# A change to a kernel

A Trainium2 kernel in Tile for eight cores. Each change is traced through the code before it is run; then its result is given, and at the end why.

## The inputs

From the reference program:

~~~python
D_MODEL = 2048
BATCH = 1
SEQ = 256
DEPTH = 1
D_CONV = 512
N_CONV_GROUPS = 4
D_ATT = 1024
N_HEADS = 8
HEAD_DIM = 128
D_CFM = 512
N_CFM_GROUPS = 4
D_MIX = D_CONV + D_ATT + D_CFM
D_IN = 3 * D_CONV + 3 * D_ATT + 2 * D_CFM
SHORT_CONV_W = 3
CFM_CONV_W = 31
MOBA_BLOCK = 256
MOBA_TOPK = 3
Q_CHUNK = 64
N_GROUPS = 4
EXPERTS_PER_GROUP = 8
N_EXPERTS = N_GROUPS * EXPERTS_PER_GROUP
TOPK_IN_GROUP = 2
D_EXPERT = 512
ROW_BLOCK = 128
EPS = 1e-6
NEG = -1e30
kernel_name = 'hymba_parallel_conv_moba_conformer_hmoe'
_drawn_inputs = setup_float32
def setup_float32(seed: int = 0) -> dict:
    key = jax.random.key(0)
    ks = jax.random.split(key, 20)
    L, D = DEPTH, D_MODEL
    def nrm(k, shape, scale):
        return jax.random.normal(k, shape, jnp.float32) * scale
    return {
        'x': nrm(ks[0], (BATCH, SEQ, D), 1.0),
        'norm1_g': 1.0 + nrm(ks[1], (L, D), 0.01),
        'w_in': nrm(ks[2], (L, D, D_IN), D ** -0.5),
        'conv_a_w': nrm(ks[3], (L, SHORT_CONV_W, D_CONV), SHORT_CONV_W ** -0.5),
        'conv_c_w': nrm(ks[4], (L, CFM_CONV_W, D_CFM), CFM_CONV_W ** -0.5),
        'conv_c_b': nrm(ks[5], (L, D_CFM), 0.01),
        'ln_c_g': 1.0 + nrm(ks[6], (L, D_CFM), 0.01),
        'ln_c_b': nrm(ks[7], (L, D_CFM), 0.01),
        'w_out': nrm(ks[8], (L, D_MIX, D), D_MIX ** -0.5),
        'norm2_g': 1.0 + nrm(ks[9], (L, D), 0.01),
        'router_g_w': nrm(ks[10], (L, D, N_GROUPS), D ** -0.5),
        'router_g_b': nrm(ks[11], (L, N_GROUPS), 0.01),
        'router_e_w': nrm(ks[12], (L, D, N_EXPERTS), D ** -0.5),
        'router_e_b': nrm(ks[13], (L, N_EXPERTS), 0.01),
        'w_gate': nrm(ks[14], (L, N_EXPERTS, D, D_EXPERT), D ** -0.5),
        'w_up': nrm(ks[15], (L, N_EXPERTS, D, D_EXPERT), D ** -0.5),
        'w_down': nrm(ks[16], (L, N_EXPERTS, D_EXPERT, D), D_EXPERT ** -0.5),
        'final_g': 1.0 + nrm(ks[17], (D,), 0.01),
    }
def setup_float32(seed=0):
    import zlib
    import numpy as np
    out = dict(_drawn_inputs(seed))
    spreads = {}
    factors = {'norm1_g': 2.909,
     'conv_c_b': 3.441,
     'ln_c_g': 14.004,
     'ln_c_b': 49.054,
     'norm2_g': 3.218,
     'router_g_b': 8.883,
     'router_e_b': 19.693,
     'final_g': 180.779}
    for name, (base, spread) in spreads.items():
        noise = np.random.default_rng([zlib.crc32(name.encode()), seed]).standard_normal(out[name].shape)
        drawn = base * np.exp(spread * noise) if base else spread * noise
        out[name] = __import__('jax').numpy.asarray(drawn.astype(out[name].dtype))
    for name, factor in factors.items():
        out[name] = (out[name] * factor).astype(out[name].dtype)
    return out
def setup_inputs():
    return {k: jnp.asarray(v).astype(jnp.bfloat16) for k, v in setup_float32(0).items()}
~~~

## The kernel

This version passes the check below. Parts that the changes do not touch are left out, as marked.

~~~python
import ml_dtypes
import numpy as np
import concourse.bass as bass
from concourse import mybir
from concourse.libnrt import PhysicalAddress, get_dma_mask_from_physical, logical_to_physical_core_id
BF = mybir.dt.bfloat16
F16 = mybir.dt.float16
F32 = mybir.dt.float32
ALU = mybir.AluOpType
ACTF = mybir.ActivationFunctionType
AX = mybir.AxisListType
AXES = ("core_a", "core_b", "hbm")
EPS = 1e-6
C = 64
C0 = 64
NE = 4
NB = 3
def input_shard_spec():
    return {
        "conv_a_w": (None, None, AXES),
        "conv_c_w": (None, None, AXES),
        "conv_c_b": (None, AXES),
# ... lines 23 to 30 left out
    }
def _core_of_rank(arm, rank):
    phys = logical_to_physical_core_id(arm.logical - arm.logical % 8 + rank, arm.node_id_4)
    return PhysicalAddress.from_phys(phys), get_dma_mask_from_physical(arm.pa.phys, phys)
def _consts(nc):
    p = np.arange(128)
    ident = (p[:, None] == p[None, :]).astype(np.float32)
# ... lines 38 to 42 left out
    iota = np.broadcast_to(np.arange(1, C + 1, dtype=np.float32), (128, C))
    first = np.where(iota <= C0, iota, -1000.0)
# ... lines 45 to 47 left out
    own = np.zeros((8, 128, 2, 32), np.float32)
# ... lines 49 to 52 left out
    own = own.reshape(8 * 128, 64).astype(ml_dtypes.bfloat16)
# ... lines 54 to 60 left out
        nc.inline_tensor(own, name="ktab_own"),
        nc.inline_tensor(slope.reshape(1024, 1), name="ktab_slope"),
    )
def kernel(tc, ins, outs):
# ... lines 65 to 67 left out
    sy, act, dve, pool_e, pe = nc.sync, nc.scalar, nc.vector, nc.gpsimd, nc.tensor
    stream = []
    def load(out_ap, in_ap, depth=5):
        i = sy.dma_start(out=out_ap, in_=in_ap)
        if len(stream) >= depth:
            tc.add_manual_dep(
                i.ins,
                stream[-depth].ins.name,
                mybir.DependencyInfo(mybir.DependencyClass.Sync, mybir.DependencyReason.DATA),
                reason="stream depth",
            )
        stream.append(i)
# ... lines 80 to 82 left out
    ):
        st_lg = cst.tile([128, 2, 37], F32, name="lg")
        xn_all = cst.tile([128, 2, 8, 256], BF, name="xn_all")
        identb = cst.tile([128, 128], BF, name="identb")
        tabb = cst.tile([128, 128 + 64 + 2 * C], BF, name="tabb")
        tabf = cst.tile([128, 256], F32, name="tabf")
        own = cst.tile([128, 2, 32], BF, name="own")
        slope = cst.tile([128, 1], F32, name="slope")
        gT2 = cst.tile([128, 16], F32, name="gT2")
        rbias = cst.tile([128, 36], BF, name="rbias")
        tri, sel, iota, iota_all = tabb[:, 0:128], tabb[:, 128:192], tabb[:, 192 : 192 + C], tabb[:, 192 + C : 192 + 2 * C]
        identf, grpf = tabf[:, 0:128], tabf[:, 128:256]
        gf = cst.tile([128, 512], BF, name="gf")
        onesb = cst.tile([128, 128], BF, name="onesb")
        onesf = cst.tile([128, 128], F32, name="onesf")
        act.dma_start(out=identb[:], in_=tab_i[:])
        x_sb = wp.tile([128, 2, 2048], BF, name="x_sb", tag="Xg0")
# ... lines 100 to 105 left out
        epst = cst.tile([128, 1], F32, name="epst")
        act.preload_act_table_set("natural_log_exp_and_others")
        pool_e.memset(epst[:], EPS)
        pool_e.memset(onesb[:], 1.0)
        def rsqrt(dst, src, scale, part=slice(0, 128)):
            act.activation(dst, src, ACTF.Ln, bias=epst[part], scale=scale)
            act.activation(dst, dst, ACTF.Exp, scale=-0.5)
        pool_e.memset(onesf[:], 1.0)
        def load_expert(e, slot):
# ... lines 115 to 118 left out
            for q in range(4):
                g = wp.tile([128, 4, 2, 512], BF, name="wgu", tag=f"{slot}g{q}")
# ... lines 121 to 125 left out
            for q in range(4):
                d = wp.tile([128, 4, 512], BF, name="wd", tag=f"{slot}d{q}")
# ... lines 128 to 134 left out
        with tc.sbuf_pool(name="pa", bufs=1) as pa, tc.psum_pool(name="psd", bufs=1) as pd, tc.psum_pool(name="psa", bufs=7) as psp:
            def bank():
                return psp.tile([128, 512], F32, name="bk", tag="bk")
            def bankb():
                return psp.tile([128, 1024], BF, name="bkb", tag="bk")
            ln_src = pa.tile([1, 512], F32, name="ln_src")
            ln_dst = pa.tile([8, 512], F32, name="ln_dst")
            ac_src = pa.tile([128, 2, 256], BF, name="ac_src")
            ac_dst = pa.tile([128, 8, 2, 256], BF, name="ac_dst")
            yb_src = pa.tile([128, 256], F16, name="yb_src")
            yb_dst = pa.tile([128, 8, 256], F16, name="yb_dst")
            st_src = pa.tile([128, 2, 37], F32, name="st_src")
            st_dst = pa.tile([128, 8, 2, 37], F32, name="st_dst")
            xn_src = pa.tile([128, 2, 256], BF, name="xn_src")
# ... lines 149 to 155 left out
            gv = pa.tile([16, 128], BF, name="gv")
            act.dma_start(out=gv[:], in_=ins["norm1_g"][0].rearrange("(k p) -> k p", p=128))
            win = ins["w_in"][0].rearrange("(k p) c -> p k c", p=128)
            w12 = wp.tile([128, 16, 256], BF, name="w12", tag="Xg3")
            wq = wp.tile([128, 16, 128], BF, name="wq", tag="Xd0")
            wk = wp.tile([128, 16, 128], BF, name="wk", tag="Xd1")
            wv = wp.tile([128, 16, 128], BF, name="wv", tag="Xd2")
            wb = wp.tile([128, 16, 64], BF, name="wb", tag="Xd3")
# ... lines 164 to 183 left out
            cw = pa.tile([31, 128], BF, name="cw")
# ... lines 185 to 187 left out
            cvec = pa.tile([128, 3], BF, name="cvec")
# ... lines 189 to 191 left out
            rw = pa.tile([128, 2, 36], BF, name="rw")
# ... lines 193 to 196 left out
            g2l = pa.tile([128, 18], BF, name="g2l")
# ... lines 198 to 202 left out
            gT = pa.tile([128, 16], F32, name="gT")
            cwT = pa.tile([128, 31], F32, name="cwT")
            cvf = pa.tile([128, 5], F32, name="cvf")
            R = pa.tile([128, 256], F32, name="R")
            hi = wp.tile([128, 16, 256], BF, name="hi", tag="Xg1")
            lo = wp.tile([128, 16, 256], BF, name="lo", tag="Xg2")
            scr = wp.tile([128, 2048], BF, name="scr", tag="Bd3")
            scr2 = wp.tile([128, 2048], BF, name="scr2", tag="Bd2")
            bias = pa.tile([128, 2, 256], F32, name="bias")
            g2f = pa.tile([128, 2], F32, name="g2f")
            rwg = pa.tile([128, 2, 36], F32, name="rwg")
            xl = pa.tile([128, 2, 256], BF, name="xl")
            xl_flat = xl[:].rearrange("p a b -> p (a b)")
            wac = pa.tile([128, 8, 256], BF, name="wac")
            wyb = pa.tile([128, 8, 256], BF, name="wyb")
# ... lines 218 to 223 left out
            def fpa(name, w=256):
                return pa.tile([128, w], F32, name=name)
            ms = tc.manual_schedule(engines={mybir.EngineType.PE, mybir.EngineType.Activation, mybir.EngineType.DVE, mybir.EngineType.Pool})
            ms.__enter__()
            cbuf = wp.tile([128, 4, 256], F32, name="cbuf", tag="Bd1")
            zbuf = wp.tile([128, 1024], F32, name="zbuf", tag="Bd0")
            zp, dr = zbuf[:, 0:286], zbuf[:, 512:768]
            pT = pa.tile([128, 2, 256], F32, name="pT")
# ... lines 232 to 244 left out
            dps = pd.tile([128, 512], F32, name="dps")
            def warm(n):
                for _ in range(n):
                    pe.matmul(dps[:, 0:128], onesb[:], onesb[:], start=True, stop=True)
            def warm512(n):
                for _ in range(n):
                    pe.matmul(dps[:], onesb[:], xl_flat, start=True, stop=True)
# ... lines 252 to 255 left out
            p1 = bank()
            def xpose(k):
                xt = bankb()
                for c in range(2):
                    pe.transpose(xt[:, c * 128 : c * 128 + 128], x_sb[:, c, 128 * k : 128 * k + 128], identb[:])
                act.activation(hi[:, k], xt[:, 0:256], ACTF.Copy, scale=gT[:, k : k + 1])
                dve.scalar_tensor_tensor(lo[:, k], xt[:, 0:256], gT[:, k : k + 1], hi[:, k], ALU.mult, ALU.subtract)
            def pstep(ps, w, k, mcols=128):
                pe.matmul(ps[0:mcols, 0:256], w[:, k], hi[:, k], start=(k == 0), stop=False)
                pe.matmul(ps[0:mcols, 0:256], w[:, k], lo[:, k], start=False, stop=(k == 15))
            LAG = 12
# ... lines 267 to 271 left out
            ss = pa.tile([128, 2], F32, name="ss")
            rstd = pa.tile([128, 2], F32, name="rstd")
            rstdq = pa.tile([128, 2], F32, name="rstdq")
# ... lines 275 to 307 left out
            v = pa.tile([128, 2, 128], F32, name="v")
            sc = [bank(), bank()]
            def value(c):
                pv = bank()
                for k in range(16):
                    pe.matmul(pv[:, 0:128], hi[:, k, 128 * c : 128 * c + 128], wv[:, k], start=(k == 0), stop=False)
                    pe.matmul(pv[:, 0:128], lo[:, k, 128 * c : 128 * c + 128], wv[:, k], start=False, stop=(k == 15))
                return pv
# ... lines 316 to 318 left out
            sm = pa.tile([128, 2, 256], F32, name="sm")
            mx = pa.tile([128, 2, 3], F32, name="mx")
            ND = 21
# ... lines 322 to 362 left out
            p3 = bank()
            def bstep(k):
                pe.matmul(p3[0:64, 0:256], wb[:, k], hi[:, k], start=(k == 0), stop=(k == 15))
                pe.matmul(p3[64:128, 0:256], wb[:, k], lo[:, k], start=(k == 0), stop=(k == 15))
# ... lines 367 to 405 left out
            act.copy(ac_src[hp, 0], yac[hp])
            act.copy(ac_src[lo64, 0], yac[lo64])
            act.preload_act_table_set("natural_log_exp_and_others")
            dve.tensor_tensor(ac_src[hp, 1], yac[hp], ac_src[hp, 0], ALU.subtract)
# ... lines 410 to 414 left out
            xnT = pa.tile([128, 2, 256], F32, name="xnT")
            for m in range(2):
                for r in range(8):
                    pe.matmul(xps[m][:, 0:256], wyb[:, r, 128 * m : 128 * m + 128], yb_dst[:, r], start=False, stop=False, skip_group_check=True)
            warm512(22)
            for m in range(2):
                for r in range(8):
                    for hl in range(2):
                        pe.matmul(xps[m][:, 0:256], wac[:, r, 128 * m : 128 * m + 128], ac_dst[:, r, hl], start=False, stop=(r == 7 and hl == 1), skip_group_check=True)
                if m == 0:
                    act.copy(xnT[:, m], xps[m][:, 0:256])
                else:
                    dve.tensor_copy(xnT[:, m, 0:128], xps[m][:, 0:128])
                    act.copy(xnT[:, m, 128:256], xps[m][:, 128:256])
            xp = [bank(), bank()]
            for c in range(2):
                rp = bank()
                for m in range(2):
                    pe.matmul(rp[:, 0:36], xnT[:, m, 128 * c : 128 * c + 128], rwg[:, m], start=(m == 0), stop=(m == 1))
# ... lines 434 to 442 left out
            warm512(28)
            dve.tensor_reduce(st_lg[:], st_dst[:].rearrange("p r c f -> p c f r"), AX.X, ALU.add)
            ms.__exit__(None, None, None)
            cc_ctx.__exit__(None, None, None)
        with (
            tc.sbuf_pool(name="pb", bufs=1) as pb,
            tc.psum_pool(name="psf", bufs=1) as psf,
            tc.psum_pool(name="psb", bufs=6) as psp,
        ):
            def bank():
                return psp.tile([128, 512], F32, name="bk", tag="bk")
            def bankb():
                return psp.tile([128, 1024], BF, name="bkb", tag="bk")
            eX = load_expert(2, "X")
            eC = load_expert(3, "A")
            experts = [eA, eB, eX, eC]
            lg = st_lg
            rstd2 = cst.tile([128, 2], F32, name="rstd2")
            rsqrt(rstd2[:], lg[:, :, 36], 1.0 / 2048)
            for c in range(2):
                dve.scalar_tensor_tensor(lg[:, c, 0:36], lg[:, c, 0:36], rstd2[:, c : c + 1], rbias[:], ALU.mult, ALU.add)
            gm = cst.tile([128, 2, 1], F32, name="gm")
            dve.tensor_reduce(gm[:], lg[:, :, 0:4], AX.X, ALU.max)
            eg = cst.tile([128, 2, 4], F32, name="eg")
            dve.tensor_tensor(eg[:], lg[:, :, 0:4], gm[:].to_broadcast([128, 2, 4]), ALU.subtract)
            pen = cst.tile([128, 2, 4], F32, name="pen")
            dve.tensor_scalar(pen[:], eg[:], 0.0, -1e30, ALU.is_lt, ALU.mult)
            act.activation(eg[:], eg[:], ACTF.Exp)
            le = cst.tile([128, 2, 32], F32, name="le")
            mx8 = cst.tile([128, 2, 8], F32, name="mx8")
            for c in range(2):
                dve.tensor_tensor(
                    le[:, c].rearrange("p (g e) -> p g e", g=4),
                    lg[:, c, 4:36].rearrange("p (g e) -> p g e", g=4),
                    pen[:, c, :, None].to_broadcast([128, 4, 8]),
                    ALU.add,
                )
                dve.max(mx8[:, c], le[:, c])
            lel = cst.tile([128, 2, NE], F32, name="lel")
            dve.tensor_copy(lel[:], le[:, :, bass.ds(pid_dve * NE, NE)])
            m1 = cst.tile([128, 2, NE], F32, name="m1")
            m2 = cst.tile([128, 2, NE], F32, name="m2")
            A = cst.tile([128, 2, NE], F32, name="A")
            Ab = cst.tile([128, 2, NE], BF, name="Ab")
            G = cst.tile([128, 2, NE], F32, name="G")
            bc = [128, 2, NE]
            dve.tensor_tensor(m1[:], lel[:], mx8[:, :, 0:1].to_broadcast(bc), ALU.is_equal)
            dve.tensor_tensor(m2[:], lel[:], mx8[:, :, 1:2].to_broadcast(bc), ALU.is_equal)
            dve.tensor_tensor(m2[:], m2[:], m1[:], ALU.is_gt)
            dve.tensor_tensor(Ab[:], m1[:], m2[:], ALU.add)
            dve.tensor_tensor(A[:], m1[:], m2[:], ALU.add)
            pp = bank()
            pe.matmul(pp[:, 0:NE], tri, Ab[:, 0], start=True, stop=True)
            pe.matmul(pp[:, NE : 2 * NE], onesb[:], Ab[:, 0], start=True, stop=False)
            pe.matmul(pp[:, NE : 2 * NE], tri, Ab[:, 1], start=False, stop=True)
            pos = cst.tile([128, 2, NE], F32, name="pos")
            dve.scalar_tensor_tensor(
                pos[:].rearrange("p c e -> p (c e)"), pp[:, 0 : 2 * NE], 1.0, A[:].rearrange("p c e -> p (c e)"), ALU.add, ALU.mult
            )
            P = pb.tile([128, 2, NE, C], BF, name="P")
            GPd = pb.tile([128, 2, NE, 2, C], BF, name="GPd")
            for c in range(2):
                for e in range(NE):
                    (pool_e if c and e > 1 else dve).tensor_scalar(P[:, c, e], iota, pos[:, c, e : e + 1], rstd2[:, c : c + 1], ALU.is_equal, ALU.mult)
            pg = cst.tile([128, 2, 1], F32, name="pg")
            dve.tensor_reduce(pg[:], eg[:], AX.X, ALU.add)
            e2 = cst.tile([128, 2, 1], F32, name="e2")
            dve.tensor_tensor(e2[:], mx8[:, :, 1:2], mx8[:, :, 0:1], ALU.subtract)
            act.activation(e2[:], e2[:], ACTF.Exp)
            gg = cst.tile([128, 2, 2], F32, name="gg")
            dve.scalar_tensor_tensor(gg[:, :, 0:1], e2[:], 1.0, pg[:], ALU.add, ALU.mult)
            dve.reciprocal(gg[:, :, 0:1], gg[:, :, 0:1])
            dve.tensor_tensor(gg[:, :, 1:2], gg[:, :, 0:1], e2[:], ALU.mult)
            dve.tensor_tensor(m1[:], m1[:], gg[:, :, 0:1].to_broadcast(bc), ALU.mult)
            dve.tensor_tensor(m2[:], m2[:], gg[:, :, 1:2].to_broadcast(bc), ALU.mult)
            dve.tensor_tensor(G[:], m1[:], m2[:], ALU.add)
            pe.matmul(pp[:, 2 * NE : 3 * NE], onesb[:], Ab[:, 0], start=True, stop=False)
            pe.matmul(pp[:, 2 * NE : 3 * NE], onesb[:], Ab[:, 1], start=False, stop=True)
            cmax = cst.tile([128, 1], F32, name="cmax")
            cint = cst.tile([128, 1], mybir.dt.int32, name="cint")
            pos_x = cst.tile([128, 2, NB, NE], F32, name="pos_x")
            g_x = cst.tile([128, 2, NB, NE], F32, name="g_x")
            dve.tensor_reduce(cmax[:], pp[:, 2 * NE : 3 * NE], AX.X, ALU.max)
            dve.tensor_copy(cint[:], cmax[:])
            for b in range(NB):
                pool_e.tensor_scalar(pos_x[:, :, b], pos[:], -float(C0 + C * b), None, ALU.add)
                pool_e.tensor_copy(g_x[:, :, b], G[:])
            h2T = pb.tile([128, 16, NE, C], BF, name="h2T")
            xnf = xn_all[:].rearrange("p c r f -> p c (r f)")
            for k in range(16):
                hp_ = bank()
                for c in range(2):
                    pe.matmul(hp_[:, 0 : NE * C], xnf[:, c, bass.DynSlice(k, 128, step=16)], P[:, c].rearrange("p e s -> p (e s)"), start=(c == 0), stop=(c == 1))
                dst = h2T[:, k].rearrange("p e s -> p (e s)")
                if k % 2:
                    act.activation(dst, hp_[:, 0 : NE * C], ACTF.Copy, scale=gT2[:, k : k + 1])
                else:
                    dve.tensor_scalar(dst, hp_[:, 0 : NE * C], gT2[:, k : k + 1], None, ALU.mult)
            for c in range(2):
                for e in range(NE):
                    pool_e.tensor_scalar(GPd[:, c, e], iota[:, None, :].to_broadcast([128, 2, C]), pos[:, c, e : e + 1], G[:, c, e : e + 1], ALU.is_equal, ALU.mult)
            gpt = pb.tile([128, NE, 256], BF, name="gpt")
            gps2 = bankb()
            for e in range(NE):
                for c in range(2):
                    pe.transpose(gps2[:, e * 256 + c * 128 : e * 256 + c * 128 + 128], GPd[:, c, e].rearrange("p u s -> p (u s)"), identb[:])
            act.copy(gpt[:].rearrange("p e t -> p (e t)"), gps2[:])
            y_sb = pb.tile([128, NE, 4, 256], BF, name="y_sb")
            def activate(gu):
                sg = pb.tile([128, 256], F32, name="sg")
                sl = act.activation(sg[:], gu[:, 0:256], ACTF.Silu)
                hb = pb.tile([128, 256], BF, name="hb")
                dve.tensor_tensor(hb[:], sg[:], gu[:, 256:512], ALU.mult)
                ht = bankb()
                for fi in range(2):
                    pe.transpose(ht[:, 128 * fi : 128 * fi + 128], hb[:, 128 * fi : 128 * fi + 128], identb[:])
                hT = pb.tile([128, 2, 2, C], BF, name="hT")
                dve.tensor_copy(hT[:].rearrange("p a b s -> p (a b s)"), ht[:, 0:256])
                return hT, sl
            def gu_step(gu, lhs, rhs, k):
                for h in range(2):
                    pe.matmul(gu[64 * h : 64 * h + 64, :], lhs, rhs[:, :, 256 * h : 256 * h + 256], start=(k == 0), stop=(k == 15))
            def gate_up_mm(e, gu=None, ks=range(16)):
                wgt, _ = experts[e]
                gu = gu or bank()
                for k in ks:
                    gu_step(gu, h2T[:, k, e], wgt[k // 4][:, k % 4], k)
                return gu
            def down(w, hT, dst, i):
                yp = bank()
                for f in range(4):
                    h, fi = f // 2, f % 2
                    for dh in range(2):
                        pe.matmul(yp[64 * dh : 64 * dh + 64, 0:256], hT[:, fi, h], w[:, f, 256 * dh : 256 * dh + 256], start=(f == 0), stop=(f == 3))
                if i % 2:
                    act.copy(dst, yp[:, 0:256])
                else:
                    dve.tensor_copy(dst, yp[:, 0:256])
            def downs(e, hT):
                for q in range(4):
                    down(experts[e][1][q], hT, y_sb[:, e, q], q)
            fin2 = psf.tile([128, 512], F32, name="fin2")
            def warm(n):
                for _ in range(n):
                    pe.matmul(fin2[0:64, 0:256], onesb[:, 0:64], tabb[:, 0:256], start=True, stop=True, skip_group_check=True)
            gus = [gate_up_mm(0), gate_up_mm(1)]
            downs(0, activate(gus[0])[0])
            downs(1, activate(gus[1])[0])
            downs(2, activate(gate_up_mm(2))[0])
            extra = wp.tile([128, 2, 2048], BF, name="extra", tag="Bg3")
            pool_e.memset(extra[:], 0.0)
            load_max = nc.values_load(cint[0:1, 0:1], min_val=0, max_val=256, skip_runtime_bounds_check_because="a count of 256 tokens")
            with tc.If(load_max > C0, preferred_fallthrough_block=False):
                with tc.For_i(0, NB, 1) as b, tc.For_i(0, NE, 1) as e:
                    i = b * NE + e
                    sel_x = pb.tile([128, 2, 2], F32, name="sel_x")
                    dve.tensor_copy(sel_x[:, :, 0:1], pos_x[:].rearrange("p c b e -> p c (b e)")[:, :, bass.ds(i, 1)])
                    dve.tensor_copy(sel_x[:, :, 1:2], g_x[:].rearrange("p c b e -> p c (b e)")[:, :, bass.ds(i, 1)])
                    px = pb.tile([128, 2, C], BF, name="px")
                    gx = pb.tile([128, 2, 2, C], BF, name="gx")
                    for c in range(2):
                        dve.tensor_scalar(px[:, c], iota_all, sel_x[:, c, 0:1], rstd2[:, c : c + 1], ALU.is_equal, ALU.mult)
                        dve.tensor_scalar(
                            gx[:, c], iota_all[:, None, :].to_broadcast([128, 2, C]), sel_x[:, c, 0:1], sel_x[:, c, 1:2], ALU.is_equal, ALU.mult
                        )
                    gxt = pb.tile([128, 256], BF, name="gxt")
                    gxp = bankb()
                    for c in range(2):
                        pe.transpose(gxp[:, 128 * c : 128 * c + 128], gx[:, c].rearrange("p u s -> p (u s)"), identb[:])
                    act.copy(gxt[:], gxp[:, 0:256])
                    hx = pb.tile([128, 16, C], BF, name="hx")
                    for k in range(16):
                        hp_ = bank()
                        for c in range(2):
                            pe.matmul(hp_[:, 0:C], xnf[:, c, bass.DynSlice(k, 128, step=16)], px[:, c], start=(c == 0), stop=(c == 1))
                        dve.tensor_scalar(hx[:, k], hp_[:, 0:C], gT2[:, k : k + 1], None, ALU.mult)
                    gs = ins["w_gate"][0, bass.ds(e, 1)].rearrange("o (p k) f -> p (o k) f", p=128)
                    us = ins["w_up"][0, bass.ds(e, 1)].rearrange("o (p k) f -> p (o k) f", p=128)
                    ds_ = ins["w_down"][0, bass.ds(e, 1)].rearrange("o (k p) f -> p (o k) f", p=128)
                    gu = bank()
                    for k2 in range(8):
                        wx = wp.tile([128, 2, 2, 512], BF, name="wx", tag=f"Bd{k2 % 2}")
                        sy.dma_start(out=wx[:, :, 0, :], in_=gs[:, 2 * k2 : 2 * k2 + 2])
                        sy.dma_start(out=wx[:, :, 1, :], in_=us[:, 2 * k2 : 2 * k2 + 2])
                        for kk in range(2):
                            gu_step(gu, hx[:, 2 * k2 + kk], wx[:, kk], 2 * k2 + kk)
                    hT, _ = activate(gu)
                    yx = pb.tile([128, 4, 256], BF, name="yx")
                    for q in range(4):
                        dx = wp.tile([128, 4, 512], BF, name="dx", tag=f"Bd{2 + q % 2}")
                        sy.dma_start(out=dx[:], in_=ds_[:, :, 512 * q : 512 * q + 512])
                        down(dx, hT, yx[:, q], q)
                        xb = [bank(), bank()]
                        for c in range(2):
                            for dh in range(2):
                                hs = slice(64 * dh, 64 * dh + 64)
                                pe.matmul(
                                    xb[dh][:, 256 * c : 256 * c + 256],
                                    gxt[hs, 128 * c : 128 * c + 128],
                                    yx[hs, q],
                                    start=(c == 0),
                                    stop=True,
                                    skip_group_check=True,
                                )
                        for dh in range(2):
                            o = extra[:, :, 512 * q + 256 * dh : 512 * q + 256 * dh + 256]
                            dve.tensor_tensor(o, xb[dh][:].rearrange("p (c f) -> p c f", c=2), o, ALU.add)
            rs_dst = wp.tile([128, 4, 2, 512], BF, name="rs_dst", tag="Bg0")
            rs_src = wp.tile([128, 4, 2, 512], BF, name="rs_src", tag="Bg1")
            fall = wp.tile([128, 8, 512], BF, name="fall", tag="Bg2")
            fo = pb.tile([128, 512], BF, name="fo")
            pool_e.memset(fall[:], 0.0)
            def scatter(banks, es, q, off, w, first):
                for i, e in enumerate(es):
                    for c in range(2):
                        for dh in range(2):
                            hs = slice(64 * dh, 64 * dh + 64)
                            pe.matmul(
                                banks[dh][:, w * c : w * c + w],
                                gpt[hs, e, 128 * c : 128 * c + 128],
                                y_sb[hs, e, q, off : off + w],
                                start=(first[dh] and i == 0 and c == 0),
                                stop=True,
                                skip_group_check=True,
                            )
            with tc.collective(
                replica_groups=[list(range(8))],
                shared_outs=[rs_dst[:], fall[:]],
                sems=6,
            ) as cc:
                fin = psf.tile([128, 512], F32, name="fin")
                for j in range(4):
                    js = slice(32 * j, 32 * j + 32)
                    for t, lo_, hi_ in ((fin, 0, 256 if j == 3 else 512), (fin2, 256, 512 if j == 3 else 256)):
                        for c in range(2):
                            if lo_ < hi_:
                                pe.matmul(
                                    t[js, lo_:hi_],
                                    own[:, c],
                                    xnf[:, c, 512 * j + lo_ : 512 * j + hi_],
                                    start=(c == 0),
                                    stop=True,
                                    tile_position=(0, 32 * j),
                                    skip_group_check=True,
                                )
                f1 = pb.tile([128, 1], F32, name="f1")
                f2 = pb.tile([128, 1], F32, name="f2")
                def preacc(q):
                    acc = [bank(), bank()]
                    scatter(acc, range(3), q, 0, 256, (True, True))
                    for dh in range(2):
                        o = extra[:, :, 512 * q + 256 * dh : 512 * q + 256 * dh + 256]
                        dve.tensor_tensor(o, acc[dh][:].rearrange("p (c f) -> p c f", c=2), o, ALU.add)
                preacc(0)
                preacc(1)
                gu = gate_up_mm(3, ks=range(0, 4))
                preacc(2)
                gate_up_mm(3, gu, range(4, 8))
                preacc(3)
                gate_up_mm(3, gu, range(8, 16))
                fs = pb.tile([128, 512], BF, name="fs")
                fs2 = pb.tile([128, 256], BF, name="fs2")
                fg = pb.tile([128, 512], F32, name="fg")
                pieces = [(q, 0, 512) for q in range(3)] + [(3, 0, 256), (3, 256, 256)]
                def start3(i):
                    q, off, wid = pieces[i]
                    w = wid // 2
                    col = 512 * q + off
                    acc = [bank(), bank()]
                    pe.matmul(acc[0][:, 0 : 2 * w], identb[:], extra[:, :, col : col + w], start=True, stop=True, skip_group_check=True)
                    return acc
                def down3(i, acc):
                    q, off, wid = pieces[i]
                    w = wid // 2
                    wd = experts[3][1][q]
                    yp = bank()
                    for f in range(4):
                        h, fi = f // 2, f % 2
                        for dh in range(2):
                            pe.matmul(
                                yp[64 * dh : 64 * dh + 64, 0:w], hT[:, fi, h], wd[:, f, off + w * dh : off + w * dh + w], start=(f == 0), stop=(f == 3)
                            )
                    dve.tensor_copy(y_sb[:, 3, q, off // 2 : off // 2 + w], yp[:, 0:w])
                def view(t, i):
                    q, off, wid = pieces[i]
                    return t[:, q].rearrange("p c f -> p (c f)")[:, 2 * off : 2 * off + 2 * wid].rearrange("p (c f) -> p c f", c=2)
                def fold(i):
                    j, off, wid = pieces[i]
                    js = slice(32 * j, 32 * j + 32)
                    dst = view(rs_dst, i)
                    for c in range(2):
                        pe.matmul(
                            (fin2 if off else fin)[js, off : off + wid],
                            sel[:, 32 * c : 32 * c + 32],
                            dst[:, c],
                            start=False,
                            stop=True,
                            tile_position=(0, 32 * j),
                            skip_group_check=True,
                        )
                accs = [start3(0), start3(1)]
                hT, sl = activate(gu)
                ld = act.preload_act_table_set("natural_log_exp_and_others")
                tc.add_manual_dep(
                    ld.ins, sl.ins.name, mybir.DependencyInfo(mybir.DependencyClass.NoSync, mybir.DependencyReason.DATA), reason="table order"
                )
                down3(0, accs[0])
                for i, (q, off, wid) in enumerate(pieces):
                    w = wid // 2
                    col = 512 * q + off
                    acc = accs[i]
                    if i >= 1 and i < 4:
                        accs.append(start3(i + 1))
                    if i < 4:
                        down3(i + 1, accs[i + 1])
                    scatter(acc, (3,), q, off // 2, w, (False, True))
                    src, dst = view(rs_src, i), view(rs_dst, i)
                    act.copy(src[:, :, 0:w], acc[0][:, 0 : 2 * w].rearrange("p (c f) -> p c f", c=2))
                    dve.tensor_tensor(src[:, :, w : 2 * w], acc[1][:, 0 : 2 * w].rearrange("p (c f) -> p c f", c=2), extra[:, :, col + w : col + wid], ALU.add)
                    n = cc.remote_dma_broadcast_einops(
                        dst, src, remote_sem=cc.sems[i], rearrange="R (S a) c f -> S (R a) c f", sizes={"a": 16}
                    )
                    cc.wait_inc(cc.sems[i], n, acquire=[dst])
                for i in range(4):
                    fold(i)
                act.activation(fs[0:96], fin[0:96], ACTF.Square, accum_out=f1[0:96])
                act.activation(fs[96:128, 0:256], fin[96:128, 0:256], ACTF.Square, accum_out=f1[96:128])
                dve.tensor_tensor(fg[0:96], fin[0:96], gf[0:96], ALU.mult)
                dve.tensor_tensor(fg[96:128, 0:256], fin[96:128, 0:256], gf[96:128, 0:256], ALU.mult)
                fb = bank()
                fold(4)
                pe.matmul(fb[:, 0:1], grpf, f1[:], start=True, stop=False)
                act.activation(fs2[96:128], fin2[96:128, 256:512], ACTF.Square, accum_out=f2[96:128])
                dve.tensor_tensor(fg[96:128, 256:512], fin2[96:128, 256:512], gf[96:128, 256:512], ALU.mult)
                pe.matmul(fb[:, 0:1], grpf[96:128], f2[96:128], start=False, stop=True)
                r3 = pb.tile([128, 1], F32, name="r3")
                rsqrt(r3[:], fb[:, 0:1], 1.0)
# ... lines 780 to 789 left out
                for j in range(4):
                    for c in range(2):
                        q = 32 * j + 16 * c
                        eng = sy if c else act
                        eng.dma_start(out=ov[j, c], in_=fall[q : q + 16])
~~~

## The check

Each version is built for the chip and then run in the instruction-level simulator with its race detector on. The run must end, and the outputs must be finite and agree with the reference within bounds. A version can fail by a data race, a semaphore race, a deadlock, NaN or inf, wrong values, a read of memory that it has not written, or a refusal by the build. The simulator fills memory that was never written with NaN and refuses most reads of bytes that still belong to an earlier tile. Tile gives a tile its slot at its first write; tiles of one tag take their slots in the order in which the code first writes them, while other ready work may be reordered; a deadlock over slots is found when the kernel is built.

## Change 1, to the kernel above

~~~diff
--- before.py
+++ after.py
@@ -500,7 +500,7 @@
                 pos[:].rearrange("p c e -> p (c e)"), pp[:, 0 : 2 * NE], 1.0, A[:].rearrange("p c e -> p (c e)"), ALU.add, ALU.mult
             )
             P = pb.tile([128, 2, NE, C], BF, name="P")
-            GPd = pb.tile([128, 2, NE, 2, C], BF, name="GPd")
+            GPd = pb.tile([128, 2, 3, 2, C], BF, name="GPd")
             for c in range(2):
                 for e in range(NE):
                     (pool_e if c and e > 1 else dve).tensor_scalar(P[:, c, e], iota, pos[:, c, e : e + 1], rstd2[:, c : c + 1], ALU.is_equal, ALU.mult)
@@ -539,16 +539,35 @@
                 else:
                     dve.tensor_scalar(dst, hp_[:, 0 : NE * C], gT2[:, k : k + 1], None, ALU.mult)
             for c in range(2):
-                for e in range(NE):
-                    pool_e.tensor_scalar(GPd[:, c, e], iota[:, None, :].to_broadcast([128, 2, C]), pos[:, c, e : e + 1], G[:, c, e : e + 1], ALU.is_equal, ALU.mult)
-            gpt = pb.tile([128, NE, 256], BF, name="gpt")
+                for e in range(2):
+                    pool_e.tensor_scalar(GPd[:, c, 0, e], iota, pos[:, c, e : e + 1], G[:, c, e : e + 1], ALU.is_equal, ALU.mult)
+                for e in range(2, NE):
+                    pool_e.tensor_scalar(GPd[:, c, e - 1], iota[:, None, :].to_broadcast([128, 2, C]), pos[:, c, e : e + 1], G[:, c, e : e + 1], ALU.is_equal, ALU.mult)
+            gpt = pb.tile([128, 3, 256], BF, name="gpt")
             gps2 = bankb()
-            for e in range(NE):
+            for e in range(3):
                 for c in range(2):
                     pe.transpose(gps2[:, e * 256 + c * 128 : e * 256 + c * 128 + 128], GPd[:, c, e].rearrange("p u s -> p (u s)"), identb[:])
-            act.copy(gpt[:].rearrange("p e t -> p (e t)"), gps2[:])
-            y_sb = pb.tile([128, NE, 4, 256], BF, name="y_sb")
-            def activate(gu):
+            act.copy(gpt[:].rearrange("p e t -> p (e t)"), gps2[:, 0:768])
+            y01 = pb.tile([128, 4, 512], BF, name="y01")
+            y_sb = pb.tile([128, 2, 4, 256], BF, name="y_sb")
+            fin = psf.tile([128, 512], F32, name="fin")
+            fin2 = psf.tile([128, 512], F32, name="fin2")
+            for j in range(4):
+                js = slice(32 * j, 32 * j + 32)
+                for t, lo_, hi_ in ((fin, 0, 256 if j == 3 else 512), (fin2, 256, 512 if j == 3 else 256)):
+                    for c in range(2):
+                        if lo_ < hi_:
+                            pe.matmul(
+                                t[js, lo_:hi_],
+                                own[:, c],
+                                xnf[:, c, 512 * j + lo_ : 512 * j + hi_],
+                                start=(c == 0),
+                                stop=True,
+                                tile_position=(0, 32 * j),
+                                skip_group_check=True,
+                            )
+            def activate(gu, tag="hT0"):
                 sg = pb.tile([128, 256], F32, name="sg")
                 sl = act.activation(sg[:], gu[:, 0:256], ACTF.Silu)
                 hb = pb.tile([128, 256], BF, name="hb")
@@ -556,7 +575,7 @@
                 ht = bankb()
                 for fi in range(2):
                     pe.transpose(ht[:, 128 * fi : 128 * fi + 128], hb[:, 128 * fi : 128 * fi + 128], identb[:])
-                hT = pb.tile([128, 2, 2, C], BF, name="hT")
+                hT = pb.tile([128, 2, 2, C], BF, name="hT", tag=tag)
                 dve.tensor_copy(hT[:].rearrange("p a b s -> p (a b s)"), ht[:, 0:256])
                 return hT, sl
             def gu_step(gu, lhs, rhs, k):
@@ -578,17 +597,21 @@
                     act.copy(dst, yp[:, 0:256])
                 else:
                     dve.tensor_copy(dst, yp[:, 0:256])
-            def downs(e, hT):
-                for q in range(4):
-                    down(experts[e][1][q], hT, y_sb[:, e, q], q)
-            fin2 = psf.tile([128, 512], F32, name="fin2")
-            def warm(n):
-                for _ in range(n):
-                    pe.matmul(fin2[0:64, 0:256], onesb[:, 0:64], tabb[:, 0:256], start=True, stop=True, skip_group_check=True)
             gus = [gate_up_mm(0), gate_up_mm(1)]
-            downs(0, activate(gus[0])[0])
-            downs(1, activate(gus[1])[0])
-            downs(2, activate(gate_up_mm(2))[0])
+            gu2 = gate_up_mm(2, ks=range(0, 8))
+            hTs = [activate(gus[0])[0], activate(gus[1], "hT1")[0]]
+            for q in range(4):
+                yp = bank()
+                for f in range(4):
+                    h, fi = f // 2, f % 2
+                    for e in range(2):
+                        pe.matmul(yp[64 * e : 64 * e + 64, :], hTs[e][:, fi, h], experts[e][1][q][:, f], start=(f == 0), stop=(f == 3))
+                if q % 2:
+                    act.copy(y01[:, q], yp[:])
+                else:
+                    dve.tensor_copy(y01[:, q], yp[:])
+            gate_up_mm(2, gu2, range(8, 16))
+            hT2, _ = activate(gu2, "hT1")
             extra = wp.tile([128, 2, 2048], BF, name="extra", tag="Bg3")
             pool_e.memset(extra[:], 0.0)
             load_max = nc.values_load(cint[0:1, 0:1], min_val=0, max_val=256, skip_runtime_bounds_check_because="a count of 256 tokens")
@@ -652,54 +675,49 @@
             fall = wp.tile([128, 8, 512], BF, name="fall", tag="Bg2")
             fo = pb.tile([128, 512], BF, name="fo")
             pool_e.memset(fall[:], 0.0)
-            def scatter(banks, es, q, off, w, first):
-                for i, e in enumerate(es):
-                    for c in range(2):
-                        for dh in range(2):
-                            hs = slice(64 * dh, 64 * dh + 64)
-                            pe.matmul(
-                                banks[dh][:, w * c : w * c + w],
-                                gpt[hs, e, 128 * c : 128 * c + 128],
-                                y_sb[hs, e, q, off : off + w],
-                                start=(first[dh] and i == 0 and c == 0),
-                                stop=True,
-                                skip_group_check=True,
-                            )
+            def scatter01(banks, q):
+                for c in range(2):
+                    for dh in range(2):
+                        pe.matmul(
+                            banks[dh][:, 256 * c : 256 * c + 256],
+                            gpt[:, 0, 128 * c : 128 * c + 128],
+                            y01[:, q, 256 * dh : 256 * dh + 256],
+                            start=(c == 0),
+                            stop=True,
+                            skip_group_check=True,
+                        )
+            def scatter(banks, e, q, off, w, first):
+                for c in range(2):
+                    for dh in range(2):
+                        hs = slice(64 * dh, 64 * dh + 64)
+                        pe.matmul(
+                            banks[dh][:, w * c : w * c + w],
+                            gpt[hs, e - 1, 128 * c : 128 * c + 128],
+                            y_sb[hs, e - 2, q, off : off + w],
+                            start=(first[dh] and c == 0),
+                            stop=True,
+                            skip_group_check=True,
+                        )
+            accs = [[bank(), bank()], [bank(), bank()]]
+            for q in range(2):
+                scatter01(accs[q], q)
+            for q in range(4):
+                if q >= 2:
+                    accs.append([bank(), bank()])
+                    scatter01(accs[q], q)
+                down(experts[2][1][q], hT2, y_sb[:, 0, q], 1)
+                scatter(accs[q], 2, q, 0, 256, (False, False))
+                for dh in range(2):
+                    o = extra[:, :, 512 * q + 256 * dh : 512 * q + 256 * dh + 256]
+                    dve.tensor_tensor(o, accs[q][dh][:].rearrange("p (c f) -> p c f", c=2), o, ALU.add)
             with tc.collective(
                 replica_groups=[list(range(8))],
                 shared_outs=[rs_dst[:], fall[:]],
                 sems=6,
             ) as cc:
-                fin = psf.tile([128, 512], F32, name="fin")
-                for j in range(4):
-                    js = slice(32 * j, 32 * j + 32)
-                    for t, lo_, hi_ in ((fin, 0, 256 if j == 3 else 512), (fin2, 256, 512 if j == 3 else 256)):
-                        for c in range(2):
-                            if lo_ < hi_:
-                                pe.matmul(
-                                    t[js, lo_:hi_],
-                                    own[:, c],
-                                    xnf[:, c, 512 * j + lo_ : 512 * j + hi_],
-                                    start=(c == 0),
-                                    stop=True,
-                                    tile_position=(0, 32 * j),
-                                    skip_group_check=True,
-                                )
                 f1 = pb.tile([128, 1], F32, name="f1")
                 f2 = pb.tile([128, 1], F32, name="f2")
-                def preacc(q):
-                    acc = [bank(), bank()]
-                    scatter(acc, range(3), q, 0, 256, (True, True))
-                    for dh in range(2):
-                        o = extra[:, :, 512 * q + 256 * dh : 512 * q + 256 * dh + 256]
-                        dve.tensor_tensor(o, acc[dh][:].rearrange("p (c f) -> p c f", c=2), o, ALU.add)
-                preacc(0)
-                preacc(1)
-                gu = gate_up_mm(3, ks=range(0, 4))
-                preacc(2)
-                gate_up_mm(3, gu, range(4, 8))
-                preacc(3)
-                gate_up_mm(3, gu, range(8, 16))
+                gu = gate_up_mm(3)
                 fs = pb.tile([128, 512], BF, name="fs")
                 fs2 = pb.tile([128, 256], BF, name="fs2")
                 fg = pb.tile([128, 512], F32, name="fg")
@@ -709,7 +727,8 @@
                     w = wid // 2
                     col = 512 * q + off
                     acc = [bank(), bank()]
-                    pe.matmul(acc[0][:, 0 : 2 * w], identb[:], extra[:, :, col : col + w], start=True, stop=True, skip_group_check=True)
+                    if i >= 3:
+                        pe.matmul(acc[0][:, 0 : 2 * w], identb[:], extra[:, :, col : col + w], start=True, stop=True, skip_group_check=True)
                     return acc
                 def down3(i, acc):
                     q, off, wid = pieces[i]
@@ -722,7 +741,7 @@
                             pe.matmul(
                                 yp[64 * dh : 64 * dh + 64, 0:w], hT[:, fi, h], wd[:, f, off + w * dh : off + w * dh + w], start=(f == 0), stop=(f == 3)
                             )
-                    dve.tensor_copy(y_sb[:, 3, q, off // 2 : off // 2 + w], yp[:, 0:w])
+                    act.copy(y_sb[:, 1, q, off // 2 : off // 2 + w], yp[:, 0:w])
                 def view(t, i):
                     q, off, wid = pieces[i]
                     return t[:, q].rearrange("p c f -> p (c f)")[:, 2 * off : 2 * off + 2 * wid].rearrange("p (c f) -> p c f", c=2)
@@ -755,10 +774,14 @@
                         accs.append(start3(i + 1))
                     if i < 4:
                         down3(i + 1, accs[i + 1])
-                    scatter(acc, (3,), q, off // 2, w, (False, True))
+                    scatter(acc, 3, q, off // 2, w, (i < 3, True))
                     src, dst = view(rs_src, i), view(rs_dst, i)
-                    act.copy(src[:, :, 0:w], acc[0][:, 0 : 2 * w].rearrange("p (c f) -> p c f", c=2))
-                    dve.tensor_tensor(src[:, :, w : 2 * w], acc[1][:, 0 : 2 * w].rearrange("p (c f) -> p c f", c=2), extra[:, :, col + w : col + wid], ALU.add)
+                    for dh in range(2):
+                        o, a = src[:, :, w * dh : w * dh + w], acc[dh][:, 0 : 2 * w].rearrange("p (c f) -> p c f", c=2)
+                        if dh == 0 and i >= 3:
+                            act.copy(o, a)
+                        else:
+                            dve.tensor_tensor(o, a, extra[:, :, col + w * dh : col + w * dh + w], ALU.add)
                     n = cc.remote_dma_broadcast_einops(
                         dst, src, remote_sem=cc.sems[i], rearrange="R (S a) c f -> S (R a) c f", sizes={"a": 16}
                     )
~~~

### Trace

1. The diff, hunk by hunk.
 - `GPd` goes from 4 to 3 blocks. Block 0 holds experts 0 and 1, one per 64-column half. Blocks 1 and 2 hold experts 2 and 3, doubled.
 - `gpt` has 3 blocks, and `gps2` is copied over `0:768`. `y01` [128,4,512] is new and `y_sb` has 2 experts.
 - `fin`, `fin2` and the `own` matmuls move ahead of the experts. `activate` takes a tag for `hT`.
 - `downs` and `warm` go. Expert 2's gate/up is split in two around a joint down projection of experts 0 and 1.
 - `scatter` becomes `scatter01` plus a one-expert `scatter`. The pre-accumulation moves ahead of the collective, and expert 2's down moves after the `If`.
 - `start3` writes only for `i >= 3`. `down3` copies on ScalarE. The drain into `src` adds `extra` for both halves when `i < 3`.

2. `GPd`. Does every element read get written? For c=0, e=0 writes `GPd[:, 0, 0, 0]` and e=1 writes `GPd[:, 0, 0, 1]`, each [128,64] from `iota`. Experts 2 and 3 write `GPd[:, 0, 1]` and `GPd[:, 0, 2]`, each [128,2,64]. The same holds at c=1, so all 2·3·2·64 columns are filled. The operands are SBUF only, so GpSimd may take them.

3. `gpt`. The last transpose, e=2, c=1, lands at 640:768. The copy reads 0:768, exactly what was written, into 3·256 = 768 columns. After transposition, rows of block 0 are 0–63 = expert 0's slots and 64–127 = expert 1's. Blocks 1 and 2 repeat their expert in both halves.

4. `y01`. At q=0 the loop issues f=0 e=0, f=0 e=1, f=1 e=0, and so on to f=3 e=1. Expert e writes `yp[64 * e : 64 * e + 64, :]`: M=64, N=512, one full bank of 2 KiB. Does the start for e=1 erase expert 0's partial sum? The Trainium skill's PSUM page says a starting matmul clears the bits of the bank only on the quadrants it writes. Expert 0 holds quadrants 0–1 and expert 1 holds 2–3, so the two interleaved groups do not disturb each other. The weight index `experts[e][1][q][:, f]` with `hTs[e][:, fi, h]` keeps the old f = 2h+fi pairing. Rows 64e+s of `y01` therefore match block 0 of `gpt`.

5. `scatter01`. With K=128, one product sums both experts. For bank dh: c=0 starts and writes 0:256, clearing the bank's bits; c=1 has start False and finds clear bits at 256:512, so it overwrites. Then `scatter(accs[q], 2, ..., (False, False))` finds the bits set and adds, using `gpt[hs, 1]` and `y_sb[hs, 0, q]`. Could two row tiles meet in one bank? dh=0 (rows 0–63) only goes to bank 0 and dh=1 only to bank 1. The K=128 products occupy all rows and share rows with either 64-row tile, and expert 2's product also waits for the ScalarE copy of its `yp`.

6. `hT` tags in `pb`, one buffer each. `hTs[0]` is in hT0 and `hTs[1]` in hT1. `hT2` asks for hT1 and must wait for the joint down loop's last matmul, which precedes it in code and needs nothing from `hT2`. Does the `If` loop overwrite `hT2`, which is read afterwards? Its `activate(gu)` uses the default hT0, whose readers are over. Expert 3 also takes hT0, after the loop. No clash of names remains.

7. Banks with 6 `bk` slots. First writes run gus0, gus1, gu2, ht0, ht1, yp0: six. `yp1` needs a release; gus0 is freed once SiLU and the multiply have read it. `yp2` and `yp3` take gus1, ht0 or ht1. gu2 stays held until its second half. Could `yp3` be forced onto gu2's slot? Slots come from a free pool, and gus0, gus1, ht0 and ht1 are all freed without gu2. Next, q=0,1 of `scatter01` hold four banks, and two `yp` make six; `accs[2]` gets slots freed by `yp` copies or DVE adds that precede it. No cycle there.

8. Tail banks. gu, ht, yp(0), yp(1), acc0 ×2, yp(2), acc1 ×2, acc3[0], yp(3), acc2 ×2, acc4[0], yp(4), acc3[1], acc4[1]. acc3[0] and acc4[0] are the only ones held early; the others are drained by a ScalarE copy or a DVE add that needs only earlier work. acc0 to acc2 now get their slots at the scatter rather than in `start3`.

9. Tail values. i=0: `scatter(acc, 3, 0, 0, 256, (True, True))` starts both banks, so `acc[0]` has no stale term; both halves then add `extra` at 0:256 and 256:512. i=3: `start3` puts `extra` 1536:1664 in `acc[0][:, 0:256]`; the scatter with first False adds, a plain copy drains it, and half 1 adds 1664:1792. i=4 uses 1792:1920 and 1920:2048. Each `extra` column is counted once. `y_sb[:, 1, q, off // 2 : ...]` is written by `down3(i)` before `scatter` i reads it, and `e - 2` = 1 agrees. The DVE add has one PSUM input.

10. `fin` and `fin2`. Both tags sit in `psf`, two banks; with six in `psb` that makes eight, as before. j=0..2 write `fin` 0:512, j=3 writes `fin` 0:256 and `fin2` 256:512. Between these and `fold` nothing else writes them, since `warm` is gone and none of the printed lines after it call it. `own` and `xnf` were filled in the first phase; `xnf` is already read by the `h2T` matmuls. Lines 780 to 789 are left out, and the verdict does not lean on them.

11. Weights. Expert 2's down weights (X tags) are now read after the `If`; the loop reuses only Bd0–Bd3, last read by the joint down loop before it. Expert 3's loads into the A tags wait for gate_up(0) and the joint loop; those need A, B and X weights. `load_expert(2, "X")` is issued before `load_expert(3, "A")`, so the stream-depth edges point backwards. The body of `load_expert` is left out in part. `extra` in Bg3 waits for expert 1's gate reads, earlier in code.

12. SBUF per partition: `GPd` −512, `gpt` −512, `y01` +4096, `y_sb` −4096, `hT` +512. Net −512 bytes, so no growth.

13. Activation tables. `ld` still follows the last SiLU. The ScalarE copies in `down3` are Copy, which the skill's ScalarE page puts in every set, so either side of the load is sound.

14. Weighing. No fault was met. The riskiest new access is expert 2's accumulation onto `scatter01`'s banks without a start; it is closed by `start=(c == 0)` in `scatter01`, which sets every bit it later adds to. Next is `hT2` living across the loop, closed by the tag "hT1". The forecast is a pass, with small doubt left for slot behaviour around the held gu2.

Verdict before the run: it passes the check (chance of passing: 88 in 100).

### Result

The version passed the check.

## Why change 1 passed

A near version deadlocked:

~~~text
concourse.bass_interp.DeadlockException: Deadlock detected!
Tile hT_1246 (needed by I-1247, InstTensorCopy from kernel.py::579) is waiting for a slot of tag 'hT' (without tag= or offset=, a tile's tag is its name) of pool 'pb' (bufs=1); all of that tag's slots are held by hT_1237.
Tile wd_967 (needed by I-968, InstDMACopy from kernel.py::71) is waiting for a slot of tag 'Ad0' of pool 'wts' (bufs=1); all of that tag's slots are held by wd_236.
Tile wd_970 (needed by I-971, InstDMACopy from kernel.py::71) is waiting for a slot of tag 'Ad1' of pool 'wts' (bufs=1); all of that tag's slots are held by wd_239.
[cut]
~~~

From that version to this one:

~~~diff
--- before.py
+++ after.py
@@ -568,5 +568,5 @@
                                 skip_group_check=True,
                             )
-            def activate(gu):
+            def activate(gu, tag="hT0"):
                 sg = pb.tile([128, 256], F32, name="sg")
                 sl = act.activation(sg[:], gu[:, 0:256], ACTF.Silu)
@@ -576,5 +576,5 @@
                 for fi in range(2):
                     pe.transpose(ht[:, 128 * fi : 128 * fi + 128], hb[:, 128 * fi : 128 * fi + 128], identb[:])
-                hT = pb.tile([128, 2, 2, C], BF, name="hT")
+                hT = pb.tile([128, 2, 2, C], BF, name="hT", tag=tag)
                 dve.tensor_copy(hT[:].rearrange("p a b s -> p (a b s)"), ht[:, 0:256])
                 return hT, sl
@@ -600,5 +600,5 @@
             gus = [gate_up_mm(0), gate_up_mm(1)]
             gu2 = gate_up_mm(2, ks=range(0, 8))
-            hTs = [activate(gus[0])[0], activate(gus[1])[0]]
+            hTs = [activate(gus[0])[0], activate(gus[1], "hT1")[0]]
             for q in range(4):
                 yp = bank()
@@ -612,5 +612,5 @@
                     dve.tensor_copy(y01[:, q], yp[:])
             gate_up_mm(2, gu2, range(8, 16))
-            hT2, sl2 = activate(gu2)
+            hT2, _ = activate(gu2, "hT1")
             extra = wp.tile([128, 2, 2048], BF, name="extra", tag="Bg3")
             pool_e.memset(extra[:], 0.0)
~~~

The joint down loop reads two transposed activations at once: `pe.matmul(yp[64 * e : 64 * e + 64, :], hTs[e][:, fi, h], ...)` with e in 0 and 1. So both `hT` tiles must be alive from the second `activate` to the loop's last matmul. The pool `pb` has `bufs=1`, and tiles of one tag share that one slot.

In the near version both calls used tag `hT`. The message says so: `hT_1246`, needed by a tensor copy, waits for a slot of tag 'hT' held by `hT_1237`. The first tile is released only after the joint loop, whose matmuls also read the second, and the second cannot be written until the first is released. The `Ad0` and `Ad1` loads likely wait behind that loop, which reads expert 0's down weights.

Here `activate(gus[1], "hT1")` gives the second tile its own slot, so both are live. `hT2` also asks for `hT1`, but after the joint loop in code, and that loop needs nothing of it. The default `hT0` of the `If` body and of expert 3 comes after expert 0's readers and never displaces `hT2`. The rule comes from the message and the code: in a pool with `bufs=1`, one slot per tag, freed here after the last reader.

On a chip. No chip run of this version is shown, and a pass in the simulator leaves that open.

The trace in hindsight. The forecast was right, and step 6 decided it: it found both tiles in separate tags and the wait of `hT2` closed. It did not say that one shared tag would deadlock, and the final weighing ranked `hT2` only second.

Step 8 is right that only acc3[0] and acc4[0] are held early: `start3` writes them one piece before their own scatter, while `accs = [start3(0), start3(1)]` now makes no write. It is loose about the others: gu is drained by the SiLU and a DVE multiply, ht by a DVE copy, and the last bank, `fb`, is missing from its list. This changes nothing.

Step 11 leaned on `load_expert`, partly left out. The pass settles its doubt about weight slots, and step 14's about gu2, for the build and simulator only.

To carry over. When a loop is changed to read two tiles made by one helper together, check that the helper gives them separate tags or that the pool has enough buffers, and that a tile's last reader needs nothing of a later call that has to wait for that tile's slot.
